# A change to a kernel

A Trainium2 kernel in raw Bass. Each change is traced through the code before it is run; then its result is given, and at the end why.

## The inputs

From the reference program:

~~~python
D_MODEL = 1024
BATCH = 1
SEQ = 512
DEPTH = 1
MEM_LEN = 256
HG_HEADS = 4
HG_KEY_DIM = 128
HG_VAL_DIM = 128
HG_KW = HG_HEADS * HG_KEY_DIM
HG_VW = HG_HEADS * HG_VAL_DIM
HG_CHUNK = 64
ATT_Q_HEADS = 8
ATT_KV_HEADS = 2
ATT_GROUP = ATT_Q_HEADS // ATT_KV_HEADS
ATT_HEAD_DIM = 64
ATT_QW = ATT_Q_HEADS * ATT_HEAD_DIM
ATT_KVW = ATT_KV_HEADS * ATT_HEAD_DIM
WINDOW = 128
ATT_BLOCK = 128
ROPE_THETA = 500000.0
ROT_DIM = ATT_HEAD_DIM // 4
MEM_HEADS = 4
MEM_HEAD_DIM = D_MODEL // MEM_HEADS
D_FF = 2816
CONV_WIDTH = 3
NORM_EPS = 1e-6
IN_SPLITS = (HG_KW, HG_KW, HG_KW, HG_VW, HG_VW, ATT_QW, ATT_KVW, ATT_KVW, D_MODEL, D_MODEL)
IN_COLS = sum(IN_SPLITS)
SPLIT_IDX = [int(c) for c in np.cumsum(IN_SPLITS)[:-1]]
CHUNK = 64
Q_BLOCK = 128
EPS = 1e-6
MLA_HEADS = 8
MLA_NOPE = 64
MLA_ROPE = 32
MLA_V = 64
MLA_Q_RANK = 384
MLA_KV_RANK = 256
ROPE_BASE = 10000.0
MLA_WIDTH = MLA_HEADS * MLA_V
DSA_HEADS = 8
DSA_HEAD_DIM = 64
DSA_WIDTH = DSA_HEADS * DSA_HEAD_DIM
def setup_inputs(seed=0):
    out = dict(first_inputs(seed))
    for name, value in second_inputs(seed + 1).items():
        if name != "x":
            out[name + "_2"] = value
    return out
def setup_inputs(seed=0):
    import zlib
    import numpy as np
    out = dict(_drawn_inputs(seed))
    spreads = {}
    factors = {'norm_mix': 4.625,
     'lower_bounds': 3.299,
     'hg_norm': 6.87,
     'attn_sink': 8.0,
     'norm_mem': 8.0,
     'norm_mem_kv': 8.0,
     'norm_ffn': 3.68,
     'conv_b': 8.0,
     'final_norm': 2.766,
     'norm_g_2': 4.432,
     'g_q_lat_2': 8.0,
     'g_kv_lat_2': 8.0}
    for name, (base, spread) in spreads.items():
        noise = np.random.default_rng([zlib.crc32(name.encode()), seed]).standard_normal(out[name].shape)
        drawn = base * np.exp(spread * noise) if base else spread * noise
        out[name] = __import__('jax').numpy.asarray(drawn.astype(out[name].dtype))
    for name, factor in factors.items():
        out[name] = (out[name] * factor).astype(out[name].dtype)
    return out
~~~

## The kernel

This version passes the check below. Parts that the changes do not touch are left out, as marked.

~~~python
from contextlib import ExitStack
import numpy as np
import concourse.bass as bass
from concourse import mybir
F32, F32R, I32 = mybir.dt.float32, mybir.dt.float32r, mybir.dt.int32
ACT = mybir.ActivationFunctionType
ALU = mybir.AluOpType
AX = mybir.AxisListType
P = 128
S = 512
ST = S // P
D = 1024
DC = D // P
# ... lines 14 to 21 left out
HALF = P // 2
# ... lines 23 to 29 left out
RUN = 32
# ... lines 31 to 33 left out
FF = 2816
FC = FF // P
# ... lines 36 to 40 left out
REL_BUCKETS = 32
REL_MAX = 128
TOEP = 640
# ... lines 44 to 78 left out
    at, n = {}, 0
    for name, count in table:
        at[name] = n
        n += count
    return at, n
def q_turn(c):
    return FIRST["q_turn"] + c if c < 2 else FIRST["q_turn2"] + c - 2
def g_r(c):
    return FIRST["g_rest"] + c - 1 if c else FIRST["g_first"]
# ... lines 88 to 93 stand in the diff
ADDED, _ = running([(n, CHUNKS[n] - 1) for n in NORMS])
TURNED, _ = running([(f"head{h}", 1) for h in range(HG_HEADS)] + [("v_a", 1)] + [(f"mem{h}", 2) for h in range(MEM_HEADS)]
                    + [("v_b", 4)])
SILU, _ = running([("q_r", 4), ("g_r", 4), ("z_a", 4), ("z_b", 4)])
HALF_DONE, _ = running([("rec_mix", DC // 2), ("att_mix", DC // 2), ("uq", 3), ("ukv_k", 3), ("ukv_v", 3),
                        ("a_mix", DC // 2), ("b_mix", DC // 2)])
# ... lines 100 to 104 left out
KINDS = {
    "window": dict(heads=[0, 4, 1, 5, 2, 6, 3, 7], keys=band, per_round=8, banks=1, out="att", group=2),
    "memory": dict(heads=list(range(MEM_HEADS)), keys=lambda i: (0, 2), per_round=4, banks=2, out="mem_out", group=1),
# ... lines 108 to 158 left out
def build(nc, stream, xT, memT, pos, vecs, ident_d, const_r, const_a, const_d, sink_d, relb_d, gvec, x1_d, out_d):
    with ExitStack() as ctx:
        def sem(name):
            return ctx.enter_context(nc.semaphore(name))
        top = [1152]
# ... lines 164 to 167 left out
        def place(name, shape, dt=F32, at=None):
            size = 4 * int(np.prod(shape[1:]))
            off = aligned(size) if at is None else at
            assert off + size <= 229344, (name, off + size)
            if at is None:
                top[0] = off + size
            return nc.alloc_sbuf_tensor_at(name, shape, dt, offset=off)
        hT0 = top[0]
        hT = place("hT", [P, DC, S])
# ... lines 177 to 189 left out
        std = place("std", [P, S])
        rstd0 = aligned()
        rstd = place("rstd", [P, S])
        nt0 = aligned()
        nt = place("nt", [P, 2, S])
# ... lines 195 to 233 left out
        top[0] = gla0
# ... lines 235 to 238 left out
        wx0 = top[0]
# ... lines 240 to 247 left out
        mtA = place("mtA", [P, DC, S], at=qa0 - 4 * 12 * S)
        sgA = place("sgA", [P, 4, S], at=qa0 - 4 * 4 * S)
        mgH = place("mgH", [P, DC, S], F32R, at=qa0)
        mgL = place("mgL", [P, DC, S], F32R, at=wx0)
        top[0] = OVER
# ... lines 253 to 259 stand in the diff
        moH = place("moH", [P, DC, S], F32R)
        moL = place("moL", [P, DC, S], F32R)
        mx = place("mx", [P, 4, S])
        mPT = place("mPT", [P, 2, 2, S])
        nomask = place("nomask", [P, MEM])
        assert top[0] <= wx0 + 4 * DC * S
        top[0] = OVER
        aH = place("aH", [P, FC, S], F32R)
        aL = place("aL", [P, FC, S], F32R)
# ... lines 269 to 276 left out
        sums2 = place("sums2", [P, S], at=1775 * 128)
        top[0] = OVER
# ... lines 279 to 281 left out
        gv = place("gv", [8, TOEP])
        relb = place("relb", [REL_BUCKETS, 8])
# ... lines 284 to 291 left out
        d0 = top[0]
        top[0] = late0
        qlat = place("qlat", [P, 3, S])
# ... lines 295 to 301 left out
        top[0] = d0
# ... lines 303 to 308 left out
        b0 = top[0]
# ... lines 310 to 312 left out
        top[0] = b0
# ... lines 314 to 317 left out
        top[0] = d0
        toep = place("toep", [P, 4, S])
        ybH = place("ybH", [P, 4, S], F32R)
        ybL = place("ybL", [P, 4, S], F32R)
# ... lines 322 to 328 stand in the diff
        ga = place("ga", [P, DC, S], at=nH0)
        yo = place("yo", [P, ST, D], at=nH0 + 4 * DC * S)
# ... lines 331 to 336 stand in the diff
        def u_low(c):
            return uL[:, c, :] if c < 5 else uLx[:, c - 5, :]
        def c_a(name, a, b):
            return cA[:, AT_A[name] + a:AT_A[name] + b]
        def c_r(name, a=0, b=P):
            return cR[:, AT_R[name] + a:AT_R[name] + b]
        def c_d(name, a, b):
            return cD[:, AT_D[name] + a:AT_D[name] + b]
        landed = [sem(f"landed{i}") for i in range(RAW)]
        high_done = sem("high_done")
        split_done = sem("split_done")
        multiplied = sem("multiplied")
        freed = [sem("freed0"), sem("freed1")]
# ... lines 350 to 355 stand in the diff
        ld_x = [sem(f"ld_input{i}") for i in range(DC // 2)]
        half_done = sem("half_done")
        ld_r, st_x1, ld_x1 = sem("ld_r"), sem("st_x1"), sem("ld_x1")
        dve_own = sem("dve_own")
        sq_made, sq_added, sum_done, std_made, r_made = (
            sem(n) for n in ("sq_made", "sq_added", "sum_done", "std_made", "r_made"))
        v_turned = sem("v_turned")
        nt_made, nh_made, nl_made = sem("nt_made"), sem("nh_made"), sem("nl_made")
        sg_made = sem("sg_made")
        x1_made, gained, y_turned = sem("x1_made"), sem("gained"), sem("y_turned")
        y_left, y_right = sem("y_left"), sem("y_right")
        rot_done, rot_used, rotated = sem("rot_done"), sem("rot_used"), sem("rotated")
        f_made, lf_made, lf_turned, lh_made, lft_made, zero_one = (
            sem(n) for n in ("f_made", "lf_made", "lf_turned", "lh_made", "lft_made", "zero_one"))
        dec_done, exp_done, x_made, k_made = (sem(n) for n in ("dec_done", "exp_done", "x_made", "k_made"))
        rep_done, rep_out, kpz_made = sem("rep_done"), sem("rep_out"), sem("kpz_made")
        sc_done, masked, s_made = sem("sc_done"), sem("masked"), sem("s_made")
        cross_done, cross_out, o_done, o_out = (sem(n) for n in ("cross_done", "cross_out", "o_done", "o_out"))
        o_sq, o_sum, o_std, o_diag, o_wide = (sem(n) for n in ("o_sq", "o_sum", "o_std", "o_diag", "o_wide"))
        conv_made, fsg_made = sem("conv_made"), sem("fsg_made")
        a_sc, a_max, a_neg, a_exp, a_prob, a_turn, a_pt, a_pv = (
            sem("a_" + n) for n in ("sc", "max", "neg", "exp", "prob", "turn", "pt", "pv"))
        t_sc, t_relu, t_acc = sem("t_sc"), sem("t_relu"), sem("t_acc")
        gv_done, gv_out = sem("gv_done"), sem("gv_out")
        gains_made, eps_set, uh_made, ul_made = (sem(n) for n in ("gains_made", "eps_set", "uh_made", "ul_made"))
# ... lines 381 to 384 left out
        def _(sp):
            for c in range(0, DC, 2):
                sp.dma_start(hT[:, c:c + 2, :], xT[:, c:c + 2, :]).then_inc(ld_x[c // 2], 16)
# ... lines 388 to 405 left out
        def _(pool):
# ... lines 407 to 409 left out
            def split(r, turn_, n, used):
# ... lines 411 to 413 left out
                pool.tensor_tensor(tick[:, 1:2], tick[:, 0:1], tick[:, 0:1], ALU.add).then_inc(high_done, 1)
                pool.tensor_scalar(wH[:, r % SPL, :], ring[:, r, :], 1.0, 0.0, ALU.mult, ALU.add).then_inc(high_done, 1)
# ... lines 416 to 426 left out
        def _(pe):
            mm = nc.tensor.matmul
# ... lines 429 to 435 left out
            def norm_sum(name, width=S):
                pe.wait_ge(sq_added, ADDED[name] + CHUNKS[name] - 1)
                if NORMS.index(name):
                    pe.wait_ge(std_made, NORMS.index(name))
                mm(bank(7)[:, :width], ones[:, :], sums[:, :width], start=True, stop=True).then_inc(sum_done, 1)
# ... lines 441 to 457 left out
            def project(stage, c0, n, xs, width=S, inputs=None):
                for c in range(c0, c0 + n):
                    out = open_bank(FIRST[stage] + c)[:, :width]
                    for k, x in enumerate(xs):
# ... lines 462 to 465 left out
                        elif inputs is not None and c == c0:
                            pe.wait_ge(nl_made, SPLIT[inputs] + k + 1)
# ... lines 468 to 496 left out
            def rotate(name, n, src, raw, perm, at=None, to=None):
# ... lines 498 to 505 left out
                mm(out, perm, src, start=True, stop=True).then_inc(rot_done, 1)
# ... lines 507 to 525 left out
            def token_scales(heads):
                for h in heads:
                    pe.wait_ge(o_diag, h + 1)
                    mm(bank((5, 6, 7, 4)[h]), ones[:, :], kk[:, 1, h, :], start=True, stop=True).then_inc(o_wide, 1)
            def recurrence(beside):
# ... lines 531 to 558 left out
                def tile_decays(h, i):
# ... lines 560 to 563 left out
                    for d, name in enumerate(("Df", "Db")):
                        for x, low in ((lftH, False), (lftL, True)):
                            for g in range(2):
                                rows = slice(HALF * g, HALF * g + HALF)
# ... lines 568 to 570 left out
                def tile_scores(h, i):
# ... lines 572 to 584 left out
                    mm(pair[3][:, P * LEVELS:], kfb[:, cs], qT[:, h, cs], start=True, stop=True).then_inc(sc_done, 1)
# ... lines 586 to 617 left out
                for n in range(2):
                    pe.wait_ge(spreads, n + 1)
                    mm(bank(6 + n), c_a("pick", 0, P), wide[:, n, :], start=True, stop=True).then_inc(widened, 1)
# ... lines 621 to 657 left out
            def attention(name, terms, value, probs, turned, beside=lambda s: None, tail=lambda n: None):
# ... lines 659 to 686 left out
                def weigh(js):
# ... lines 688 to 690 left out
                    if ST * js[0] % per == 0 and rnd >= ahead:
                        pe.wait_ge(nt_made, k0 + banks * (rnd - ahead + 1))
                    for bk in range(banks):
                        out = bank(6 + (rnd % 2 if banks == 1 else bk))
                        for n_t, (t, qs) in enumerate(kind["serves"]):
                            for j in js:
                                w, rows = value(kind["heads"][j], t, bk)
# ... lines 698 to 776 left out
            def window_terms(h, i, keys):
                rows = slice(64 * (h // 4), 64 * (h // 4) + 64)
                return [(qa[rows, h % 4, P * i:P * i + P], ka[rows, keys])]
            def window_value(h, t, bk):
                rows = slice(64 * (h // 4), 64 * (h // 4) + 64)
                return va[:, t, rows], rows
            def rec_beside(s):
                if s == 0:
                    pe.wait_ge(nl_made, SPLIT["rec"] + 4)
# ... lines 786 to 804 left out
            pe.wait_ge(nl_made, SPLIT["memory"] + DC)
# ... lines 806 to 814 left out
            def mem_terms(h, i, keys):
                if i == 0:
                    for j in (6, 7):
                        out_of_bank(pe, FIRST[f"mem{h}"] + j)
                return [(mq[:, 2 * h + b, P * i:P * i + P], mk[:, 2 * h + b, :]) for b in range(2)]
            def mem_value(h, t, bk):
                return mv[:, t, 256 * h + P * bk:256 * h + P * bk + P], slice(0, P)
            attention("memory", mem_terms, mem_value, mx, mPT, mem_beside)
            project("mem_o", 0, DC, parts(moH, moL, DC), inputs="mem_out")
            project("up", 0, 1, n_parts, inputs="ffn")
            norm_sum("ffn")
            project("up", 1, 2 * FC - 1, n_parts)
            project("down", 0, DC, parts(aH, aL, FC), inputs="hidden")
            u_parts = [(uH[:, k, :], u_low(k)) for k in range(DC)]
            project("q_lat", 0, 1, u_parts, inputs="unscaled")
            pe.wait_ge(sq_added, ADDED["mix2"] + CHUNKS["mix2"] - 1)
            pe.wait_ge(eps_set, 1)
            norm_sum("final")
            mm(bank(6), ones[:, :], sums2[:, :], start=True, stop=False)
# ... lines 834 to 852 stand in the diff
            last.then_inc(rep_done, 1)
            mm(bank(2), c_d("rep_k", 0, P), pk[:, :], start=True, stop=True).then_inc(rep_done, 1)
            mm(bank(3), c_d("rep_r", 0, P), pk[:, :], start=True, stop=True).then_inc(rep_done, 1)
            rotate("second", 0, pk[:, :], FIRST["small"], c_d("rep_p", 0, P), to=6)
            def index_scores(n):
# ... lines 858 to 861 left out
                else:
                    pe.wait_ge(rep_out, 3)
                for g in range(4):
                    rows = slice(32 * g, 32 * g + 32)
# ... lines 866 to 873 stand in the diff
            ql, ck = parts(qlH, qlL, 3), parts(ckH, ckL, 2)
            pe.wait_ge(nl_made, SPLIT["q_lat"] + 3)
            halves("uq", lambda s: 2 * s, 3, 3, ql, lambda s: index_scores(3 + s))
            pe.wait_ge(nl_made, SPLIT["c_kv"] + 2)
# ... lines 878 to 884 left out
            for c in range(2):
                rotate("second", 1 + c, qp[:, c, :], FIRST["uq"] + 4 + c, c_d("perm", 0, P))
# ... lines 887 to 907 left out
            def mla_terms(h, i, keys):
                qs = slice(P * i, P * i + P)
                rows = head_rows(h)
# ... lines 911 to 938 left out
            pe.wait_ge(std_made, NORMS.index("out"))
# ... lines 940 to 950 left out
            for i in (2, 3):
                if i == 3:
                    pe.wait_ge(std_made, NORMS.index("out") + 1)
# ... lines 954 to 957 left out
        def _(act):
            A = nc.scalar.activation
# ... lines 960 to 972 left out
            def copy_out(stage, c, dst, cols=None, scale=1.0):
                b, free = product(stage, c)
                A(dst, b if cols is None else cols(b), ACT.Copy, scale=scale).then_inc(free, 1)
            def squares(name, x, ready, width=S, chunks=None):
                for c in range(CHUNKS[name]) if chunks is None else chunks:
# ... lines 978 to 984 left out
                    A(sq[:, a % 2, :width] if c else sums[:, :width], x[:, c, :], ACT.Square).then_inc(sq_made, 1)
            def deviation(name, width=S):
                i = NORMS.index(name)
                act.wait_ge(sum_done, i + 1)
                if i:
                    act.wait_ge(r_made, i)
                A(std[:, :width], bank(7)[:, :width], ACT.Sqrt, scale=1.0 / (P * CHUNKS[name]), bias=EPS).then_inc(std_made, 1)
# ... lines 992 to 994 left out
            def raw_out(stage, at, k, width=S):
                copy_out(stage, at, vraw[:, k % 2, :width], lambda b: b[:, :width])
            def turned_out(stage, at, k, dst, width=S, scale=1.0, few=P):
                act.wait_ge(v_turned, k + 1)
                copy_out(stage, at, dst, lambda b: b[:, :width].rearrange("p (t k) -> p t k", k=P)[:, :, :few], scale)
            def value_out(stage, j, dst):
                if j in RAW_AT:
                    raw_out(stage, j, TURNED[stage] + RAW_AT.index(j))
                else:
                    c = TURN_AT.index(j)
                    turned_out(stage, j, TURNED[stage] + c, dst[:, :, P * c:P * c + P])
# ... lines 1006 to 1012 stand in the diff
            def sigmoids(stage, chunks):
                for c in chunks:
                    b, _ = product(stage, c)
                    y = SILU[stage] + c
                    if c >= 2:
                        out_of_bank(act, FIRST[stage] + c - 2)
                    A(sgb[:, y % 2, :], b, ACT.Sigmoid).then_inc(sg_made, 1)
            def head_out(h, j):
                stage = f"head{h}"
                if j < 2:
                    b, free = product(stage, j)
                    A(kk[:, j, h, :], b, ACT.Sigmoid).then_inc(free, 1)
                elif j == 2:
# ... lines 1026 to 1028 left out
                    A(sgb[:, h % 2, :], b, ACT.Sigmoid).then_inc(sg_made, 1)
# ... lines 1030 to 1033 left out
            def recurrence(beside):
                two = [x[:, :].rearrange("p (b t) -> p b t", b=2) for x in pair]
                def logs(h):
                    act.wait_ge(f_made, h + 1)
                    A(lg[:, :, :], lf[:, :, :], ACT.Ln).then_inc(lf_made, 1)
                def logs_high(h):
                    act.wait_ge(lf_turned, h + 1)
                    A(lftH[:, :, :, :].rearrange("p d t k -> p (d t k)"), pair[1][:, :], ACT.Copy).then_inc(lh_made, 1)
# ... lines 1042 to 1065 left out
                A(trig[:, 1, :], rest[:, 1, :], ACT.Sin, bias=float(np.pi / 2)).then_inc(waves, 1)
# ... lines 1067 to 1070 left out
                A(sinA[:, :], bank(6), ACT.Copy).then_inc(tables, 1)
# ... lines 1072 to 1075 left out
                for h in range(HG_HEADS):
# ... lines 1077 to 1094 left out
                    if not more:
                        act.wait_ge(o_sum, 1)
                        A(ocol[:, 0:4 * h], bank(3)[:, 0:4 * h], ACT.Sqrt, scale=1.0 / P, bias=EPS).then_inc(o_std, 1)
                    act.wait_ge(o_done, h + 1)
                    A(kk[:, 0, h, :], bank(2), ACT.Square).then_inc(o_sq, 1)
                    A(qT[:, h, :], bank(2), ACT.Copy).then_inc(o_out, 1)
            def last_deviation():
                act.wait_ge(o_sum, 2)
                A(ocol[:, 12:16], bank(4)[:, 0:4], ACT.Sqrt, scale=1.0 / P, bias=EPS).then_inc(o_std, 1)
            def attention(name, probs, turned, dst, sink=False, beside=lambda s: None, tail=lambda n: None):
# ... lines 1105 to 1108 left out
                def exponents(x):
# ... lines 1110 to 1116 left out
                    A(px, px, ACT.Exp, bias=st[:, 1:2], accum_out=st[:, 2:3]).then_inc(a_exp, 1)
                def turned_probs(x):
# ... lines 1119 to 1123 left out
                    A(turned[:, j % 2, a:b, P * i:P * i + P],
                      bank(4 + u % 2)[:, :P * (b - a)].rearrange("p (t q) -> p t q", q=P), ACT.Copy).then_inc(a_pt, 1)
# ... lines 1126 to 1141 left out
            def mix_out(stage, k, sg, before=None):
                if k % 4 < 2:
# ... lines 1144 to 1149 left out
                    bk, free = product(stage, k)
                    A(sg[:, c % ring, :], bk, ACT.Sigmoid).then_inc(free, 1)
            def merge(stage, sg, dst, name, before, beside=lambda p: None):
                for k in range(16):
                    mix_out(stage, k, sg, before)
                    if k % 4 == 1:
                        beside(k // 4)
                    if k % 4 == 1 and k >= 4:
                        for c in (k // 2 - 2, k // 2 - 1):
                            high(name, c, dst[:, c, :])
                for c in (DC - 2, DC - 1):
                    high(name, c, dst[:, c, :])
# ... lines 1162 to 1165 left out
            squares("mix", hT, lambda c: act.wait_ge(ld_x[c // 2], 16))
# ... lines 1167 to 1174 left out
            A(lbs[:, 16:32], lbs[:, 16:32], ACT.Exp).then_inc(lb_exp, 1)
# ... lines 1176 to 1191 left out
            for c in range(4):
# ... lines 1193 to 1197 left out
                A(gs[:, c, :], gr[:, c, :], ACT.Sigmoid).then_inc(sg_made, 1)
# ... lines 1199 to 1201 left out
            attention("window", wx, wPT, attH, sink=True,
                      beside=lambda s: [mix_out("rec_mix", k, sgA) for k in mix_done(s)])
            barrier()
            act.dma_start(memx[:, :, :], memT).then_inc(ld_mem, 16)
            merge("att_mix", sgA, mgH, "merged", "rec_mix",
                  lambda p: squares("memory", memx, lambda c: act.wait_ge(ld_mem, 16), MEM, (2 * p, 2 * p + 1)))
# ... lines 1208 to 1239 left out
            for j in range(FC):
# ... lines 1241 to 1243 left out
                A(sgb[:, j % 2, :], cv[:, j % 2, :], ACT.Sigmoid).then_inc(fsg_made, 1)
                if j >= 1:
                    high("hidden", j - 1, aH[:, j - 1, :])
            high("hidden", FC - 1, aH[:, FC - 1, :])
            act.wait_ge(gains_made, 1)
            for c in range(DC):
                out_of_bank(act, FIRST["down"] + c)
                A(uH[:, c, :], hT[:, c, :], ACT.Copy, scale=g12[:, c:c + 1]).then_inc(uh_made, 1)
                for n, total in ((0, sums), (1, sums2)):
                    a = ADDED["final"] + 2 * (c - 1) + n
                    if c:
                        act.wait_ge(sq_added, a - 1)
                    if c == DC - 1 and n == 0:
                        i = NORMS.index("final")
                        A(warm[:, i:i + 1], ones[:, 0:1], ACT.Sqrt)
                    A(sq[:, a % 2, :] if c else total[:, :], hT[:, c, :], ACT.Square,
                      scale=vcol("final_norm", c) if n else 1.0).then_inc(sq_made, 1)
            act.dma_start(cD[:, :], const_d).then_inc(ld_d, 16)
            act.dma_start(relb[:, :], relb_d).then_inc(ld_d, 16)
# ... lines 1263 to 1275 stand in the diff
            copy_out("q_idx", 1, qi[:, 1, :])
            highs("q_lat", qlH, 3)
            copy_out("small", 0, pk[:, :])
            deviation("c_kv")
            highs("c_kv", ckH, 2)
            sigmoids("z_a", [0])
            act.wait_ge(rep_done, 1)
            A(wtok[:, :, :], bank(4).rearrange("p (t k) -> p t k", k=P)[:, :, 64:64 + IDX_HEADS], ACT.Copy,
              scale=IDXW_SCALE).then_inc(rep_out, 1)
# ... lines 1285 to 1292 stand in the diff
                for half in range(2):
# ... lines 1294 to 1301 stand in the diff
            for s in range(3):
# ... lines 1303 to 1314 stand in the diff
                    copy_out(stage, j, (qb if stage == "q_b" else kb)[:, j, :])
                elif stage == "v_b":
                    value_out(stage, j, vB)
                else:
# ... lines 1319 to 1321 left out
            attention("mla", dx, dPT, yaH, beside=lambda s: [dsa_copy(*item) for item in dsa_done(s)],
# ... lines 1323 to 1325 left out
            def load_bias(h, done):
                act.dma_start(toep[:, h % 4, :], bass.AP(gvec.tensor, h * P * TOEP + P - 1, [[TOEP - 1, P], [1, S]])).then_inc(done, 16)
# ... lines 1328 to 1339 left out
            act.dma_start(hT[:, :, :], x1_d).then_inc(ld_x1, 16)
            merge("b_mix", sgD, mg2H, "merged2", "a_mix")
            squares("out", hT, residual("out2"))
            act.wait_ge(sum_done, NORMS.index("out") + 1)
            A(ycol[:, :], bank(0)[:, :ST], ACT.Sqrt, scale=1.0 / D, bias=EPS).then_inc(std_made, 1)
            act.wait_ge(r_made, NORMS.index("out") + 1)
            for i in range(ST):
                act.wait_ge(y_turned, i + 1)
                A(yo[:, i, S:], bank(OUT_BANK[i][1]), ACT.Copy, scale=ycol[:, i:i + 1]).then_inc(y_right, 1)
        @block.vector
        def _(dve):
# ... lines 1351 to 1361 left out
                g = FIRST[stage] + c
                dve.wait_ge(multiplied, ENDS[g])
                return bank(g % 2), freed[g % 2]
            def open_split(name, c, width=S):
# ... lines 1366 to 1376 stand in the diff
                dve.wait_ge(sq_made, SQUARE[name] + c + 1)
                if a:
                    dve.wait_ge(sq_added, a)
                V.tensor_tensor(sums[:, :width], sums[:, :width], sq[:, a % 2, :width], ALU.add).then_inc(sq_added, 1)
# ... lines 1381 to 1399 stand in the diff
            def silu(stage, chunks, dst, scale=None):
                for c in chunks:
                    dve.wait_ge(sg_made, SILU[stage] + c + 1)
                    b, free = product(stage, c)
                    sg = sgb[:, (SILU[stage] + c) % 2, :]
                    if scale is None:
                        V.tensor_tensor(dst[:, c, :], b, sg, ALU.mult).then_inc(free, 1)
                    else:
                        V.scalar_tensor_tensor(out=dst[:, c, :], in0=b, scalar=scale, in1=sg,
                                               op0=ALU.mult, op1=ALU.mult).then_inc(free, 1)
            def rotate(name, n, x, cos, sin, at=None, to=None):
# ... lines 1411 to 1420 left out
                V.tensor_tensor(x, x, part, ALU.add).then_inc(rotated, 1)
            def residual(stage, name, chunks=range(DC), after=lambda c: None):
                for c in chunks:
                    b, free = product(stage, c)
                    V.tensor_tensor(hT[:, c, :], b, hT[:, c, :], ALU.add).then_inc(free, 1)
# ... lines 1426 to 1447 left out
            def recurrence():
# ... lines 1449 to 1453 left out
                def keys(h):
# ... lines 1455 to 1458 left out
                    V.tensor_tensor(kfb[:, :], kk[:, 0, h, :], kk[:, 1, h, :], ALU.add).then_inc(k_made, 1)
# ... lines 1460 to 1505 left out
                def select(h, i):
# ... lines 1507 to 1516 left out
                    V.tensor_reduce(Sg[:, i, P * i:P * i + P], lev[:, :, :].rearrange("p l t -> p t l"),
                                    AX.X, ALU.add).then_inc(s_made, 1)
# ... lines 1519 to 1523 left out
                def queries(h):
                    dve.wait_ge(sg_made, SILU["q_r"] + h + 1)
                    b, free = product(f"head{h}", 2)
                    V.scalar_tensor_tensor(out=qT[:, h, :], in0=b, scalar=HG_SCALE, in1=sgb[:, h % 2, :],
                                           op0=ALU.mult, op1=ALU.mult).then_inc(free, 1)
# ... lines 1529 to 1586 left out
            def normed_output(h):
                out = open_split("rec", h)
                dve.wait_ge(o_wide, h + 1)
                V.tensor_tensor(out, qT[:, h, :], bank((5, 6, 7, 4)[h]), ALU.mult).then_inc(nt_made, 1)
                if h:
                    low("rec", h - 1, recH, recL)
            def rotary_angles():
# ... lines 1594 to 1601 left out
                src = ang[:, None, :].broadcast_to([P, 2, RUN])
                for piece in (PI_A, PI_B, PI_C):
                    own(V.scalar_tensor_tensor(out=rest[:, :, :], in0=turn[:, :, :], scalar=-piece, in1=src,
                                               op0=ALU.mult, op1=ALU.add))
                    src = rest[:, :, :]
# ... lines 1607 to 1616 left out
            def cosines():
                dve.wait_ge(widened, 2)
                V.tensor_scalar(cosA[:, :], bank(7), vcol("still", 0), None, ALU.add).then_inc(tables, 1)
            def attention(name, x_buf, scale, mask, hi, lo, bias=None, sink=False, gate=None,
                          beside=lambda s: None, tail=lambda n: None):
# ... lines 1622 to 1625 left out
                def row_max(x):
# ... lines 1627 to 1632 left out
                    sx, src, by = x_buf[:, u % 4, :w], bank(2 + u % 2)[:, :w], scale
                    if bias is not None:
                        own(V.scalar_tensor_tensor(out=sx, in0=src, scalar=scale, in1=bias(h, i),
                                                   op0=ALU.mult, op1=ALU.add))
                        src, by = sx, 1.0
# ... lines 1638 to 1656 left out
                for s in range(steps + out_lag + 3):
# ... lines 1658 to 1667 left out
                    if 0 <= y < n and y % per == per - 1:
                        rnd = y // per
                        for bk in range(banks):
# ... lines 1671 to 1673 left out
                            src = bank(6 + (rnd % 2 if banks == 1 else bk))
                            if gate is None:
                                V.tensor_copy(out, src).then_inc(nt_made, 1)
                            else:
                                V.tensor_tensor(out, src, gate[:, c, :], ALU.mult).then_inc(nt_made, 1)
                    y = group * (s - out_lag - 2) + group - 1
                    if 0 <= y < n and y % per == per - 1:
                        for bk in range(banks):
                            low(kind["out"], (y // per) * banks + bk, hi, lo)
            def mix_branch(stage, c, sg, use):
# ... lines 1684 to 1686 left out
                if c % 2:
                    dve.wait_ge(multiplied, ENDS[g])
                else:
                    dve.wait_ge(half_done, HALF_DONE[stage] + p + 1)
                use(c, bank(g % 2), sg[:, c % sg.shape[1], :], freed[g % 2])
# ... lines 1692 to 1703 stand in the diff
                    beside(p)
                    for c in (2 * p, 2 * p + 1):
                        mix_branch(stage, c, sg, use)
                low(name, DC - 1, hi, lo)
            dve.wait_ge(ld_vec, 16)
            accumulate_all("mix")
            inverse("mix")
            norm("mix", hT, "norm_mix", nH, nL)
# ... lines 1712 to 1731 left out
            attention("window", wx, ATT_SCALE, band_mask, attH, attL, sink=True,
                      beside=lambda s: [first_branch("rec_mix", c, sgA, mtA) for c in branches_done(s)],
                      tail=lambda n: first_branch("rec_mix", 6 + n, sgA, mtA))
            barrier()
            def add_memory(p):
# ... lines 1737 to 1743 stand in the diff
                    out = open_split(name, c)
                    out_of_bank(dve, FIRST[stage] + c)
                    V.tensor_scalar(out, hT[:, c, :], vcol(gain, c), None, ALU.mult).then_inc(nt_made, 1)
                    if c:
                        low(name, c - 1, nH, nL)
                return use
            norm("memory", memx, "norm_mem_kv", mnH, mnL, MEM,
                 lambda c: residual("mix_out", "mem", [c // 2 - 2]) if c in (4, 6) else None)
            scale_queries = with_gain("mix_out", "mem", "norm_mem")
            for c in range(2):
                scale_queries(c)
            residual("mix_out", "mem", range(2, DC), scale_queries)
            low("mem", DC - 1, nH, nL)
            own(V.memset(nomask[:, :], 0.0))
            def mem_query(h, b):
                bk, free = product(f"mem{h}", 4 + 2 * b)
                V.tensor_tensor(mq[:, 2 * h + b, :], bk, rstd[:, :], ALU.mult).then_inc(free, 1)
# ... lines 1761 to 1769 left out
            V.tensor_tensor(g12[:, :], vec[:, VEC["final_norm"]:VEC["final_norm"] + DC],
                            vec[:, VEC["norm_g_2"]:VEC["norm_g_2"] + DC], ALU.mult).then_inc(gains_made, 1)
# ... lines 1772 to 1775 left out
            for j in range(FC):
                w = [vcol("conv_w", 3 * j + t) for t in range(3)]
                x, y = gpad[:, j % 2, :], cv[:, j % 2, :]
                b, free = product("up", 2 * j)
                V.tensor_tensor(x[:, 1:S + 1], b, rstd[:, :], ALU.mult).then_inc(free, 1)
# ... lines 1781 to 1783 left out
                V.scalar_tensor_tensor(out=y, in0=x[:, 2:S + 2], scalar=w[2], in1=y,
                                       op0=ALU.mult, op1=ALU.add).then_inc(conv_made, 1)
# ... lines 1786 to 1789 left out
                b, free = product("up", 2 * j + 1)
                V.tensor_tensor(fu[:, j % 2, :], b, sgb[:, j % 2, :], ALU.mult).then_inc(free, 1)
                out_of_bank(dve, FIRST["up"] + 2 * j + 1)
                V.tensor_tensor(out, fu[:, j % 2, :], x[:, 1:S + 1], ALU.mult).then_inc(nt_made, 1)
                if j:
                    low("hidden", j - 1, aH, aL)
            low("hidden", FC - 1, aH, aL)
            V.memset(eps[:, :], EPS).then_inc(eps_set, 1)
            def add_squares(c):
                for n, total in ((0, sums), (1, sums2)):
                    a = ADDED["final"] + 2 * (c - 1) + n
                    dve.wait_ge(sq_made, SQUARE["final"] + 2 * c + n + 1)
                    dve.wait_ge(sq_added, a)
                    V.tensor_tensor(total[:, :], total[:, :], sq[:, a % 2, :], ALU.add).then_inc(sq_added, 1)
            for c in range(DC):
                if c >= 2:
                    add_squares(c - 1)
                b, free = product("down", c)
                V.tensor_tensor(hT[:, c, :], b, hT[:, c, :], ALU.add).then_inc(free, 1)
                dve.wait_ge(uh_made, c + 1)
                V.scalar_tensor_tensor(out=u_low(c), in0=hT[:, c, :], scalar=g12[:, c:c + 1], in1=uH[:, c, :].bitcast(F32),
                                       op0=ALU.mult, op1=ALU.subtract).then_inc(ul_made, 1)
            add_squares(DC - 1)
            dve.wait_ge(std_made, NORMS.index("final") + 1)
            V.reciprocal(sums2[:, :], std[:, :]).then_inc(r_made, 1)
            dve.wait_ge(r_made, NORMS.index("final") + 1)
            def scaled(stage, c, dst):
                b, free = product(stage, c)
                V.tensor_tensor(dst[:, c, :], b, sums2[:, :], ALU.mult).then_inc(free, 1)
# ... lines 1819 to 1827 stand in the diff
            for c in range(2):
# ... lines 1829 to 1838 stand in the diff
            inverse("c_kv")
            norm("c_kv", ckv, "g_kv_lat_2", ckH, ckL)
            silu("z_a", [0], za)
            dve.wait_ge(ld_d, 32)
            dve.wait_ge(rep_out, 3)
            rotate("second", 0, kp[:, :], c_d("cos", 0, S), c_d("sin", 0, S), to=6)
            dve.wait_ge(rotated, ROTATE["second"] + 1)
            for g in range(2):
                V.tensor_scalar(kpz[:, g, :], kp[:, :], c_d("parity", g, g + 1), None, ALU.mult).then_inc(kpz_made, 1)
# ... lines 1848 to 1855 left out
            def index_sum(n):
# ... lines 1857 to 1859 left out
                for k in range(4):
                    h, done = 4 * h4 + k, 4 * n + k
                    dve.wait_ge(t_relu, 2 * n + k // 2 + 1)
                    if h:
                        dve.wait_ge(t_acc, done)
# ... lines 1865 to 1875 stand in the diff
                    top_keys(1, r)
                index_sum(n)
            for r in range(6, 10):
                top_keys(1, r)
            for c in range(2):
                rotate("second", 1 + c, qp[:, c, :], c_d("cos", 0, S), c_d("sin", 0, S))
# ... lines 1882 to 1885 left out
            def causal_mask(i):
                return c_d("causal", S - P * (i + 1), S)
# ... lines 1888 to 1895 left out
            attention("mla", dx, MLA_SCALE, causal_mask, yaH, yaL, gate=za, beside=mla_beside,
# ... lines 1897 to 1904 left out
                if h >= 4 and i == 0:
                    dve.wait_ge(ld_late[h - 4], 16)
                return toep[:, h % 4, S - P * (i + 1):]
            attention("dsa", dx, ATT_SCALE, top_mask, ybH, ybL, gate=zb, bias=head_bias,
# ... lines 1909 to 1915 stand in the diff
                V.tensor_tensor(hT[:, c, :], b, hT[:, c, :], ALU.add).then_inc(free, 1)
                out_of_bank(dve, FIRST["out2"] + c)
                V.tensor_scalar(ga[:, c, :], hT[:, c, :], vcol("final_g_2", c), None, ALU.mult).then_inc(gained, 1)
                if 1 <= c < DC - 1:
                    accumulate("out", c)
            dve.wait_ge(std_made, NORMS.index("out") + 1)
            V.reciprocal(ycol[:, :], ycol[:, :]).then_inc(r_made, 1)
            dve.wait_ge(r_made, NORMS.index("out") + 1)
# ... lines 1924 to 1926 left out
def level_constants():
# ... lines 1928 to 1930 left out
    for l in range(LEVELS):
        c = 1 << l
        for b in range(HALF // c):
# ... lines 1934 to 1942 left out
            lo, hi = slice(mid - c, mid), slice(mid, mid + c)
# ... lines 1944 to 1971 left out
def constants_d():
# ... lines 1973 to 1984 left out
    onehot = np.zeros((P, TOEP), np.float32)
    onehot[bucket, np.arange(TOEP)] = 1.0
# ... lines 1987 to 2000 left out
def weight_stream(a):
# ... lines 2002 to 2020 left out
    q_lat, c_kv, k_rope, z_a, q_b, k_b, v_b, z_b, q_idx, k_idx, w_idx, gate_a2, gate_b2 = np.split(w2, cuts, 1)
# ... lines 2022 to 2062 left out
    named.update(conv_w=conv, lower=lower, inv_freq=inv, still=still)
# ... lines 2064 to 2067 left out
def kernel(**inputs):
# ... lines 2069 to 2082 left out
    x1_d = nc.dram_tensor("x1_d", (P, DC, S), F32).ap()
# ... lines 2084 to 2087 left out
~~~

## The check

Each version is built for the chip and then run in the instruction-level simulator with its race detector on. The run must end, and the outputs must be finite and agree with the reference within bounds. A version can fail by a data race, a semaphore race, a deadlock, NaN or inf, wrong values, a read of memory that it has not written, or a refusal by the build. The simulator fills memory that was never written with NaN and refuses most reads of bytes that still belong to an earlier tile. The race detector takes semaphore waits and drains, with what follows from them, as order. Queue order serves between TensorE's matmuls and transposes, except in the row-tile case below; on another engine it does not order a compute instruction's write after an earlier compute instruction's read, whatever the distance. It also counts as data races, when nothing orders them, two engines on one PSUM bank and 32-partition quadrant, reads included; two matmuls from different row tiles of one tiling mode into one bank and quadrant; and two Pool instructions in which different Q7 cores both read or both write the same 16 partitions, the cores being counted from each operand's start partition. A wait on an engine's compute instruction covers its earlier compute instructions. Most reads of SBUF or PSUM bytes last written under another tensor's name are refused, padding included.

## Change 1, to the kernel above

~~~diff
--- before.py
+++ after.py
@@ -88,6 +88,8 @@
 SPLIT, _ = running([("mix", DC), ("rec", 4), ("att", 4), ("merged", DC), ("memory", DC), ("mem", DC),
                     ("mem_out", DC), ("ffn", DC), ("hidden", FC), ("mix2", DC), ("q_lat", 3),
                     ("c_kv", 2), ("y_a", 4), ("y_b", 4), ("merged2", DC)])
+IN_BANKS = {SPLIT[n] + c for n in ("mix", "merged", "memory", "mem", "ffn", "hidden", "mix2", "q_lat", "c_kv", "merged2")
+            for c in range({"hidden": FC, "q_lat": 3, "c_kv": 2}.get(n, DC))}
 NORMS = ["mix", "memory", "mem", "ffn", "final", "mix2", "q_lat", "c_kv", "out"]
 CHUNKS = {n: {"q_lat": 3, "c_kv": 2}.get(n, DC) for n in NORMS}
 SQUARE, _ = running([(n, CHUNKS[n]) for n in NORMS])
@@ -253,7 +255,7 @@
         memx = place("memx", [P, DC, MEM])
         mnH = place("mnH", [P, DC, MEM], F32R)
         mnL = place("mnL", [P, DC, MEM], F32R, at=wx0 + 4 * DC * S)
-        addA = place("addA", [P, 2, S])
+        top[0] += 4 * 2 * S
         mk = place("mk", [P, DC, MEM])
         mv = place("mv", [P, 2, D])
         mq = place("mq", [P, DC, S])
@@ -322,7 +324,6 @@
         mtD = place("mtD", [P, DC, S])
         sgD = place("sgD", [P, 2, S], at=rl0)
         assert top[0] <= b0
-        addD = place("addD", [P, 2, S], at=d0)
         mg2L = place("mg2L", [P, DC, S], F32R, at=b0)
         mg2H = place("mg2H", [P, DC, S], F32R, at=late0 + 4 * 8 * S)
         OUT_BANK = [(2, 3), (4, 5), (6, 1), (7, 0)]
@@ -331,6 +332,8 @@
         pair = [ctx.enter_context(nc.psum_tensor(f"pair{i}", [P, 2 * S], F32)) for i in range(4)]
         def bank(b):
             return pair[b // 2][:, S * (b % 2):S * (b % 2) + S]
+        def split_at(k, width=S):
+            return (bank(4 + k % 2) if k in IN_BANKS else nt[:, k % 2, :])[:, :width]
         def vcol(name, c):
             i = VEC[name] + c
             return vec[:, i:i + 1]
@@ -350,6 +353,7 @@
         phase = sem("phase")
         ld_vec, ld_a, ld_pos, ld_mem, ld_d, ld_toep, st_gvec, st_out = (
             sem(n) for n in ("ld_vec", "ld_a", "ld_pos", "ld_mem", "ld_d", "ld_toep", "st_gvec", "st_out"))
+        scale_out = sem("scale_out")
         ones_set, borders, angles, waves, spreads, widened, tables, lb_diff, lb_exp = (
             sem(n) for n in ("ones_set", "borders", "angles", "waves", "spreads", "widened", "tables", "lb_diff", "lb_exp"))
         ld_late = [sem(f"ld_late{h}") for h in range(4)]
@@ -834,19 +838,18 @@
             mm(bank(6), eps[:, :], sums[:, :], start=False, stop=True).then_inc(sum_done, 1)
             project("q_lat", 1, 2, u_parts)
             project("c_kv", 0, 2, u_parts)
-            pe.wait_ge(ld_d, 32)
-            rows = slice(0, REL_BUCKETS)
-            mm(bank(4)[0:8, :], relb[:, :], c_d("onehot", 0, S)[rows, :], start=True, stop=True)
-            mm(bank(5)[0:8, :TOEP - S], relb[:, :], c_d("onehot", S, TOEP)[rows, :], start=True, stop=True).then_inc(gv_done, 1)
+            def relative_bias(a, b):
+                rows = slice(0, REL_BUCKETS)
+                mm(bank(7)[0:8, :b - a], relb[:, :], c_d("onehot", a, b)[rows, :], start=True, stop=True).then_inc(gv_done, 1)
             project("q_idx", 0, 1, n_parts, inputs="mix2")
+            norm_sum("q_lat")
             project("q_idx", 1, 1, n_parts)
-            norm_sum("q_lat")
+            norm_sum("c_kv")
             project("small", 0, 1, n_parts)
-            norm_sum("c_kv")
             project("z_a", 0, 1, n_parts)
             out_of_bank(pe, FIRST["small"])
-            pe.wait_ge(gv_out, 2)
-            pe.wait_ge(std_made, NORMS.index("final") + 1)
+            pe.wait_ge(nl_made, SPLIT["c_kv"] + 2)
+            pe.wait_ge(ld_d, 32)
             for i in range(ST):
                 cs = slice(P * i, P * i + P)
                 last = nc.tensor.transpose(bank(4)[:, cs], pk[:, cs], ident[:, :])
@@ -866,8 +869,12 @@
                     last = mm(bank(2 + g)[:, :w], qi[rows, h4, P * i:P * i + P], ki[rows, :w], start=True, stop=True)
                 last.then_inc(t_sc, 1)
             project("z_a", 1, 1, n_parts)
+            pe.wait_ge(std_made, NORMS.index("c_kv") + 1)
+            relative_bias(0, S)
             index_scores(0)
             project("z_a", 2, 1, n_parts)
+            pe.wait_ge(gv_out, 1)
+            relative_bias(S, TOEP)
             index_scores(1)
             project("z_a", 3, 1, n_parts)
             index_scores(2)
@@ -1006,7 +1013,7 @@
             def high(name, c, dst, width=S):
                 k = SPLIT[name] + c
                 act.wait_ge(nt_made, k + 1)
-                A(dst, nt[:, k % 2, :width], ACT.Copy).then_inc(nh_made, 1)
+                A(dst, split_at(k, width), ACT.Copy).then_inc(nh_made, 1)
             def highs(name, dst, chunks, width=S):
                 for c in range(chunks):
                     high(name, c, dst[:, c, :], width)
@@ -1263,13 +1270,10 @@
             act.wait_ge(sum_done, NORMS.index("mix2") + 1)
             A(std[:, :], bank(6), ACT.Sqrt, scale=1.0 / D, bias=EPS * EPS).then_inc(std_made, 1)
             act.wait_ge(r_made, NORMS.index("final") + 1)
+            A(bank(2), sums2[:, :], ACT.Copy).then_inc(scale_out, 1)
             A(std[:, :], bank(7), ACT.Sqrt, scale=1.0 / D, bias=EPS).then_inc(std_made, 1)
             highs("mix2", nH, DC)
             squares("q_lat", qlat, lambda c: out_of_bank(act, FIRST["q_lat"] + c))
-            act.wait_ge(gv_done, 1)
-            A(gv[:, :S], bank(4)[0:8, :], ACT.Copy).then_inc(gv_out, 1)
-            A(gv[:, S:], bank(5)[0:8, :TOEP - S], ACT.Copy).then_inc(gv_out, 1)
-            act.wait_ge(gv_out, 2)
             copy_out("q_idx", 0, qi[:, 0, :])
             deviation("q_lat")
             squares("c_kv", ckv, lambda c: out_of_bank(act, FIRST["c_kv"] + c))
@@ -1285,8 +1289,6 @@
             for n, (b, dst) in enumerate(((2, ki), (3, kp))):
                 act.wait_ge(rep_done, 2 + n)
                 A(dst[:, :], bank(b), ACT.Copy).then_inc(rep_out, 1)
-            act.wait_ge(x1_made, DC)
-            act.dma_start(x1_d, hT[:, :, :]).then_inc(st_x1, 16)
             def index_relu(n):
                 w = P * (n // 2 + 2)
                 act.wait_ge(t_sc, n + 1)
@@ -1294,8 +1296,12 @@
                     two = pair[1 + half][:, :].rearrange("p (b t) -> p b t", b=2)[:, :, :w]
                     A(two, two, ACT.Relu, scale=IDX_SCALE).then_inc(t_relu, 1)
             sigmoids("z_a", [1])
+            act.wait_ge(gv_done, 1)
+            A(gv[:, :S], bank(7)[0:8, :], ACT.Copy).then_inc(gv_out, 1)
             index_relu(0)
             sigmoids("z_a", [2])
+            act.wait_ge(gv_done, 2)
+            A(gv[:, S:], bank(7)[0:8, :TOEP - S], ACT.Copy).then_inc(gv_out, 1)
             index_relu(1)
             sigmoids("z_a", [3])
             index_relu(2)
@@ -1303,12 +1309,15 @@
                 for c in (2 * s, 2 * s + 1):
                     copy_out("uq", c, qn[:, c, :] if c < 4 else qp[:, c - 4, :])
                 index_relu(3 + s)
+            act.wait_ge(x1_made, DC)
+            act.dma_start(x1_d, hT[:, :, :]).then_inc(st_x1, 16)
             for c in range(4):
                 copy_out("ukv_k", c, kn[:, c, :])
             for i in range(ST):
                 copy_out("ukv_v", i, vA[:, i, :])
             barrier()
             act.wait_ge(st_x1, 16)
+            act.wait_ge(gv_out, 2)
             act.dma_start(gvec, gv[:, None, :].broadcast_to([8, P, TOEP])).then_inc(st_gvec, 16)
             def dsa_copy(stage, j):
                 if stage in ("q_b", "k_b"):
@@ -1366,11 +1375,11 @@
                 k = SPLIT[name] + c
                 if k >= 2:
                     dve.wait_ge(nl_made, k - 1)
-                return nt[:, k % 2, :width]
+                return split_at(k, width)
             def low(name, c, hi, lo, width=S):
                 k = SPLIT[name] + c
                 dve.wait_ge(nh_made, k + 1)
-                V.tensor_tensor(lo[:, c, :], nt[:, k % 2, :width], hi[:, c, :].bitcast(F32),
+                V.tensor_tensor(lo[:, c, :], split_at(k, width), hi[:, c, :].bitcast(F32),
                                 ALU.subtract).then_inc(nl_made, 1)
             def accumulate(name, c, width=S):
                 a = ADDED[name] + c - 1
@@ -1381,19 +1390,21 @@
             def accumulate_all(name, width=S):
                 for c in range(1, CHUNKS[name]):
                     accumulate(name, c, width)
+            def scale_of(name):
+                return {"memory": bank(2), "q_lat": bank(3), "c_kv": bank(2)}.get(name, rstd)
             def inverse(name, width=S):
                 i = NORMS.index(name)
                 dve.wait_ge(std_made, i + 1)
-                V.reciprocal(rstd[:, :width], std[:, :width]).then_inc(r_made, 1)
+                V.reciprocal(scale_of(name)[:, :width], std[:, :width]).then_inc(r_made, 1)
                 dve.wait_ge(r_made, i + 1)
-            def normed(out, x, gain, c, width=S):
-                return V.scalar_tensor_tensor(out=out, in0=x[:, c, :], scalar=vcol(gain, c), in1=rstd[:, :width],
+            def normed(name, out, x, gain, c, width=S):
+                return V.scalar_tensor_tensor(out=out, in0=x[:, c, :], scalar=vcol(gain, c), in1=scale_of(name)[:, :width],
                                               op0=ALU.mult, op1=ALU.mult)
             def norm(name, x, gain, hi, lo, width=S, beside=lambda c: None):
                 chunks = CHUNKS[name]
                 for c in range(chunks):
                     beside(c)
-                    normed(open_split(name, c, width), x, gain, c, width).then_inc(nt_made, 1)
+                    normed(name, open_split(name, c, width), x, gain, c, width).then_inc(nt_made, 1)
                     if c:
                         low(name, c - 1, hi, lo, width)
                 low(name, chunks - 1, hi, lo, width)
@@ -1692,12 +1703,12 @@
             def first_branch(stage, c, sg, mt):
                 mix_branch(stage, c, sg, lambda c, src, g, free:
                            V.tensor_tensor(mt[:, c, :], src, g, ALU.mult).then_inc(free, 1))
-            def merge(stage, sg, mt, add, name, hi, lo, beside=lambda p: None):
+            def merge(stage, sg, mt, name, hi, lo, beside=lambda p: None):
                 def use(c, src, g, free):
                     out = open_split(name, c)
-                    V.tensor_tensor(add[:, c % 2, :], src, g, ALU.mult).then_inc(free, 1)
+                    V.tensor_tensor(bank(2 + c % 2), src, g, ALU.mult).then_inc(free, 1)
                     out_of_bank(dve, FIRST[stage] + 4 * (c // 2) + 2 + c % 2)
-                    V.tensor_tensor(out, add[:, c % 2, :], mt[:, c, :], ALU.add).then_inc(nt_made, 1)
+                    V.tensor_tensor(out, bank(2 + c % 2), mt[:, c, :], ALU.add).then_inc(nt_made, 1)
                     if c:
                         low(name, c - 1, hi, lo)
                 for p in range(DC // 2):
@@ -1737,7 +1748,7 @@
                 for c in (2 * p, 2 * p + 1):
                     if c:
                         accumulate("memory", c, MEM)
-            merge("att_mix", sgA, mtA, addA, "merged", mgH, mgL, add_memory)
+            merge("att_mix", sgA, mtA, "merged", mgH, mgL, add_memory)
             inverse("memory", MEM)
             def with_gain(stage, name, gain):
                 def use(c):
@@ -1819,9 +1830,11 @@
             scaled("q_lat", 0, qlat)
             for c in range(DC):
                 V.scalar_tensor_tensor(out=open_split("mix2", c), in0=hT[:, c, :], scalar=g12[:, c:c + 1],
-                                       in1=sums2[:, :], op0=ALU.mult, op1=ALU.mult).then_inc(nt_made, 1)
+                                       in1=bank(2) if c > 1 else sums2[:, :], op0=ALU.mult, op1=ALU.mult).then_inc(nt_made, 1)
                 if c:
                     low("mix2", c - 1, nH, nL)
+                if c == 1:
+                    dve.wait_ge(scale_out, 1)
                 if c in (1, 4):
                     scaled("q_lat", 1 + c // 4, qlat)
             low("mix2", DC - 1, nH, nL)
@@ -1829,10 +1842,6 @@
                 scaled("c_kv", c, ckv)
             accumulate_all("q_lat")
             inverse("mix2")
-            for c in range(DC):
-                V.scalar_tensor_tensor(out=hT[:, c, :], in0=hT[:, c, :], scalar=vcol("final_norm", c), in1=rstd[:, :],
-                                       op0=ALU.mult, op1=ALU.mult).then_inc(x1_made, 1)
-            dve.wait_ge(x1_made, DC)
             inverse("q_lat")
             accumulate_all("c_kv")
             norm("q_lat", qlat, "g_q_lat_2", qlH, qlL)
@@ -1865,11 +1874,18 @@
                     V.scalar_tensor_tensor(out=acc, in0=bank(2 + k)[:, :w], scalar=wtok[:, i, h:h + 1],
                                            in1=acc if h else c_d("causal", S - w, S),
                                            op0=ALU.mult, op1=ALU.add).then_inc(t_acc, 1)
+            def final_normed(chunks):
+                for c in chunks:
+                    V.scalar_tensor_tensor(out=hT[:, c, :], in0=hT[:, c, :], scalar=vcol("final_norm", c), in1=rstd[:, :],
+                                           op0=ALU.mult, op1=ALU.mult).then_inc(x1_made, 1)
             index_sum(0)
+            final_normed(range(0, 3))
             silu("z_a", [2], za)
             index_sum(1)
+            final_normed(range(3, 6))
             silu("z_a", [3], za)
             index_sum(2)
+            final_normed(range(6, DC))
             dve.wait_ge(t_acc, 8)
             for n in (3, 4, 5):
                 for r in (2 * n - 6, 2 * n - 5):
@@ -1909,7 +1925,7 @@
                       beside=lambda s: [first_branch("a_mix", c, sgD, mtD) for c in branches_done(s)],
                       tail=lambda n: first_branch("a_mix", 6 + n, sgD, mtD))
             barrier()
-            merge("b_mix", sgD, mtD, addD, "merged2", mg2H, mg2L)
+            merge("b_mix", sgD, mtD, "merged2", mg2H, mg2L)
             dve.wait_ge(ld_x1, 16)
             for c in range(DC):
                 b, free = product("out2", c)
~~~

### Trace

1. Hunks in order.
   - `IN_BANKS` names split indices; `split_at` sends them to PSUM banks 4/5, the rest to `nt`.
   - `addA` becomes a gap; `addD` goes.
   - `scale_out` is new.
   - PE: the bias matmuls move to bank 7 beside `z_a`; the `q_lat` and `c_kv` sums move earlier or later by one projection; waits on `gv_out` and `std_made` become a wait on `nl_made`.
   - ACT: `high` reads `split_at`; `sums2` is copied to bank 2; `gv` copies and the `x1_d` store move later.
   - DVE: `scale_of` puts the scales of `memory` and `c_kv` in bank 2 and of `q_lat` in bank 3; `merge` uses banks 2/3 for its product; `mix2` reads bank 2 for c > 1; the final norm of `hT` moves between index sums.

2. Indices. `SPLIT` runs mix 0, rec 8, att 12, merged 16, memory 24, mem 32, mem_out 40, ffn 48, hidden 56, mix2 78, q_lat 86, c_kv 89, y_a 91, y_b 95, merged2 99. The sets rec, att, mem_out, y_a and y_b stay in `nt`; those are the ones made beside a recurrence or attention that uses banks 4 to 7. `FC` is 22, so 56 + 22 = 78 agrees.

3. One split slot. For k = 16: DVE writes bank 4 (`nt_made`), ACT `high` waits `nt_made` 17 and reads, DVE `low` waits `nh_made` 17 and reads. For k = 18, `open_split` waits `nl_made` 17, which is `low` of 16. Between those, k = 17 works in bank 5. So no two engines meet in a bank, and DVE's write after its own read is ordered by its own semaphore. For k = 90 the wait is `nl_made` 89, `low` of 88. Same shape.

4. Who else uses banks 4/5 at the edges?
   - mix: PE's projections wait `nl_made, SPLIT[inputs] + k + 1` for k up to 7, so later PE work follows the last `low`.
   - merged: `barrier()` stands before it; the window attention is done.
   - mem to the memory attention: mem's splits precede `mem_query` on DVE, and scores need `mq`; PE's transposes into bank 4 follow.
   - ffn: attention's bank 4/5 copies (`a_pt`) precede the value products that DVE read for mem_out, so the chain through PE closes it.
   - merged2: a barrier stands before it.

5. `merge` on banks 2/3. The first op writes bank 2 + c % 2 from a projection bank and `sg`; the second reads it with `mt` in SBUF. Each has one PSUM input, as the Trainium skill requires of VectorE. Is the write at c = 2 ordered after the read at c = 0? `open_split` at c = 2 waits for `low(0)`, issued in `use(1)` after that read. Last trip c = 7 waits for `low(5)`, issued in `use(6)` after the read of bank 2 at c = 6. So `inverse("memory")`, which then writes bank 2, is also ordered. The read-after-write inside a trip is held by `out_of_bank`, which waits on the first op's `free`.

6. Memory scale. `normed` has in0 `memx`, in1 bank 2, out bank 4/5: one PSUM input, fp32 output. The next writer of bank 2 is a PE score for memory attention, after `mq`, after these DVE ops. `inverse` waits its own `r_made` before use.

7. `scale_out`. ACT waits `r_made` for final, copies `sums2` to bank 2, increments to 1. DVE at c = 0, 1 uses `sums2`; at the end of c = 1 it waits `scale_out` 1; c = 2..7 read bank 2. DVE still reads `sums2` in `scaled`; two readers of SBUF do no harm. ACT's copy needs nothing from c ≥ 2, so no cycle arises.

8. `inverse("c_kv")` writes bank 2 after mix2's read at c = 7. `inverse("mix2")` waits its own `r_made` in between, covering the read. `inverse("q_lat")` writes bank 3, idle since memory attention. PE next writes banks 2 and 3 (`rep_k`, `rep_r`) and bank 4 after `pe.wait_ge(nl_made, SPLIT["c_kv"] + 2)`, which is after every `normed` read and every `high`/`low` there.

9. Deadlock in the new order? PE: q_idx 0, sum q_lat, q_idx 1, sum c_kv, small, z_a 0, wait `nl_made` 91. Sum q_lat needs DVE `accumulate_all("q_lat")`, needing ACT `squares("q_lat")`, which needs the `q_lat` products, issued before. ACT `deviation("q_lat")` lets DVE pass `inverse("q_lat")`; ACT `squares("c_kv")` feeds `accumulate_all("c_kv")`; `copy_out("q_idx", 1)` needs q_idx 1, issued before sum c_kv. Sum c_kv waits `std_made` 7, given by that deviation. `highs("c_kv")` precedes `sigmoids("z_a", [0])`, and DVE finishes the c_kv split before `silu`. No cycle.

10. Bank 6 lost the wait on `std_made` final. Sum q_lat already waited `std_made` 6, so both reads of banks 6 and 7 are over before `rotate(..., to=6)`.

11. Bias in bank 7. PE waits `std_made` 8, ACT's c_kv read of bank 7. First matmul, `gv_done` 1; ACT copies columns 0..511, `gv_out` 1; PE waits it before the 128-column matmul, `gv_done` 2; ACT copies the rest. ACT order (sigmoid 1, copy, relu 0, sigmoid 2, copy, relu 1) matches PE's order. The later `rotate("second", 1 + c, ...)` hides its bank; its product is raw `uq`, copied by ACT after both `gv` copies. `ld_d` 32 is waited before. The `gvec` store waits `gv_out` 2.

12. Final norm. `rstd` is written by `inverse("mix2")`. Does a visible write overwrite it before `final_normed(range(6, DC))`? `q_lat` and `c_kv` now go to banks 3 and 2, and `out` uses `ycol`; no. `rstd0` and `nt0` are recorded for other placements, but the lines that may use them are left out, so nothing is concluded. `hT` chunks 0-2, 3-5, 6-7 are each done once; earlier ACT reads of `hT` were waited through `sq_made` and `uh_made`, DVE's own through `r_made`. `x1_made` reaches 8 after `index_sum(2)`, before ACT waits it after `index_relu(5)`; DVE needs no ACT work beyond that point to get there. The reload of `hT` follows `st_x1`.

13. Space: the `addA` gap keeps its size, and `addD` was placed with `at=d0`, so without it no offset changes. One more semaphore; no visible limit is near. `split_at` and `scale_of` are sliced as access patterns, and the added PSUM writes are fp32.

14. Forecast: no fault is found in the printed lines. The riskiest access is bank 2 passing from the ACT copy through mix2 and the c_kv scale to `rep_k`, closed by `pe.wait_ge(nl_made, SPLIT["c_kv"] + 2)`. The residual doubt is an unseen alias of `rstd`, whose life grew. The version should pass.

Verdict before the run: it passes the check (chance of passing: 76 in 100).

### Result

The version passed the check. It also gave the right result on a Trainium2 chip.

## Why change 1 passed

A near version failed with a data race:

~~~text
PsumBankConflict: PSUM bank conflict (core 0): DVE READ(pair1) and the earlier Activation READ(pair1) both use PSUM bank 2, partitions 0-31, and nothing orders them: the earlier instruction is Activation instruction #465 and engine DVE is only synchronized with Activation instructions through #464.
Prior Instruction I-8795 : ACT Activation wait:S[r_made]>=5 out=[dt.float32@sums2_133_set:[[512, 128], [1, 512]]] in=[dt.float32@pair1_set:[[1024, 128], [1, 512]], 0, 1, 0] func=ActivationFunctionType.Copy  update:S[scale_out]++1
[cut]
~~~

From that version to this one:

~~~diff
--- before.py
+++ after.py
@@ -1271,5 +1271,5 @@
             A(std[:, :], bank(6), ACT.Sqrt, scale=1.0 / D, bias=EPS * EPS).then_inc(std_made, 1)
             act.wait_ge(r_made, NORMS.index("final") + 1)
-            A(sums2[:, :], bank(2), ACT.Copy).then_inc(scale_out, 1)
+            A(bank(2), sums2[:, :], ACT.Copy).then_inc(scale_out, 1)
             A(std[:, :], bank(7), ACT.Sqrt, scale=1.0 / D, bias=EPS).then_inc(std_made, 1)
             highs("mix2", nH, DC)
@@ -1823,18 +1823,19 @@
             add_squares(DC - 1)
             dve.wait_ge(std_made, NORMS.index("final") + 1)
-            V.reciprocal(bank(2), std[:, :]).then_inc(r_made, 1)
+            V.reciprocal(sums2[:, :], std[:, :]).then_inc(r_made, 1)
             dve.wait_ge(r_made, NORMS.index("final") + 1)
             def scaled(stage, c, dst):
                 b, free = product(stage, c)
                 V.tensor_tensor(dst[:, c, :], b, sums2[:, :], ALU.mult).then_inc(free, 1)
+            scaled("q_lat", 0, qlat)
             for c in range(DC):
                 V.scalar_tensor_tensor(out=open_split("mix2", c), in0=hT[:, c, :], scalar=g12[:, c:c + 1],
-                                       in1=bank(2), op0=ALU.mult, op1=ALU.mult).then_inc(nt_made, 1)
+                                       in1=bank(2) if c > 1 else sums2[:, :], op0=ALU.mult, op1=ALU.mult).then_inc(nt_made, 1)
                 if c:
                     low("mix2", c - 1, nH, nL)
                 if c == 1:
                     dve.wait_ge(scale_out, 1)
-                if c in (1, 3, 5):
-                    scaled("q_lat", c // 2, qlat)
+                if c in (1, 4):
+                    scaled("q_lat", 1 + c // 4, qlat)
             low("mix2", DC - 1, nH, nL)
             for c in range(2):
~~~

The tightest place is bank 2 while the `mix2` split begins. ACT's `A(bank(2), sums2[:, :], ACT.Copy).then_inc(scale_out, 1)` writes that bank, and DVE later reads it as `in1`. In this version DVE uses `sums2[:, :]` at c = 0 and 1, executes `dve.wait_ge(scale_out, 1)` at the end of c = 1, and takes `bank(2) if c > 1`. So the copy is complete before DVE first touches the bank here.

The near version ran the copy the other way. DVE wrote the reciprocal into `bank(2)`, ACT read it into `sums2`, and DVE read `in1=bank(2)` at once from c = 0, with the `scale_out` wait only after c = 1. Its message names the Activation Copy, `out` sums2, `in` pair1, as the earlier instruction, and a DVE READ of pair1 with nothing ordering them. The DVE instruction is not printed; likely it is the `mix2` op at c = 0.

The deciding rule stands in the message and in the check's text: two engines on one PSUM bank and quadrant must be ordered, reads included. The Trainium skill's PSUM page says the same of the chip: a ScalarE read with a VectorE read of one bank and quadrant at the same time raises `PSUM_COLLISION`. The near version on a chip: not run.

The trace in hindsight. The forecast was right. Step 7 decided it: `sums2` at c = 0 and 1, the wait on `scale_out` 1, bank 2 from c = 2 to 7. Its "two readers of SBUF do no harm" fits, since ACT's copy and DVE both only read `sums2`. Step 14 ranked the same bank's passage from the ACT copy to `rep_k` riskiest, but the wait it named, `pe.wait_ge(nl_made, SPLIT["c_kv"] + 2)`, closes only the later hand-over; the near version failed at the earlier one, which step 7 had closed.

The recounted numbers hold: `SPLIT` offsets to 99, `nl_made` 91, `std_made` 6, 7 and 8, `x1_made` 8. Step 1 is wrong in one detail that does not touch the verdict: it says that the `q_lat` and `c_kv` sums move "earlier or later by one projection", but in the diff both move earlier, `q_lat` ahead of `q_idx` 1 and `c_kv` ahead of `small`. 

Step 12 left aliases of `rstd` open on unprinted lines, and step 11 did not see which bank `rotate` uses; the pass settles both for the simulator, and the chip gave the right result.

To carry over. When a scale is moved into a PSUM bank and copied between engines, check that every access of that bank by the other engine, reads against reads included, is ordered before or after the copy, as here by a wait for the copy's semaphore, and that the trips before the wait use the SBUF copy.
